# A change to a kernel

A Trainium2 kernel in Tile. Each change is traced through the code before it is run; then its result is given, and at the end why.

## The reference

~~~python
import numpy as np
def setup_inputs():
    batch, heads, seq, dim = 8, 8, 512, 64
    return {
        "q": np.random.randn(batch, heads, seq, dim).astype(np.float32),
        "k": np.random.randn(batch, heads, seq, dim).astype(np.float32),
    }
def reference(q: np.ndarray, k: np.ndarray) -> np.ndarray:
    scale = 1.0 / np.sqrt(q.shape[-1])
    return (np.einsum('bhqd,bhkd->bhqk', q, k) * scale).astype(np.float32)
import numpy as _np_drawn
_drawn = setup_inputs
def setup_inputs():
    _np_drawn.random.seed(56809997)
    return _drawn()
~~~

## The kernel

This version passes the check below.

~~~python
import concourse.bass as bass
import concourse.tile as tile
from concourse import bass_utils, mybir
def kernel_body(
    tc: tile.TileContext,
    q: bass.AP,
    k: bass.AP,
    out: bass.AP,
):
    nc = tc.nc
    B, H, S, D = q.shape
    scale = 1.0 / (D ** 0.5)
    P = 128
    Q = 32
    UNITS = B // 2
    G = H // 2
    M = P // (2 * H)
    R = S // M
    J = R // 2
    RO = 8
    U = S // RO
    JJ = J // RO
    PAIRS = RO
    ALL = 2 * B
    f32 = mybir.dt.float32
    bf16 = mybir.dt.bfloat16
    mult = mybir.AluOpType.mult
    names = ["ready", "zeroed", "pe", "next0", "next1", "act0", "act1", "dve0", "dve1"]
    sem = {name: nc.alloc_semaphore(name) for name in names}
    load_sems = [nc.alloc_semaphore(f"load{n}") for n in range(2 * UNITS)]
    parts = [load_sems[0]] + [nc.alloc_semaphore(f"load0_{n}") for n in range(1, 4)]
    store_sems = [nc.alloc_semaphore(f"store{n}") for n in range(3)]
    q_r = q.rearrange("(v b) (x s h) (m j) d -> v (s h m) (b x) (j d)", b=2, x=2, s=2, j=R)
    k_r = k.rearrange("(v b) (x s h) (m j) d -> v (s h m) (b x) (j d)", b=2, x=2, s=2, j=R)
    out_r = out.rearrange("(v b) (x s h) (u i) k -> v s b (h u) x (i k)", b=2, x=2, s=2, i=RO)
    bigs = [nc.alloc_sbuf_tensor(f"big{n}", [P, 2, RO, S], f32)[:] for n in range(3)]
    xb = nc.alloc_sbuf_tensor("xb", [P, 2 * UNITS, J, D, 2], bf16)[:]
    kT = nc.alloc_sbuf_tensor("kT", [P, 2 * G, S], bf16)[:]
    qz = nc.alloc_sbuf_tensor("qz", [P, 2 * G, RO, P], bf16)[:]
    pss = [nc.alloc_psum_tensor(f"ps{n}", [P, 2, S], f32)[:] for n in range(4)]
    xw = xb.rearrange("p n w d e -> p n (w d e)").bitcast(f32).rearrange(
        "p n (w d) -> p n w d", d=D)
    kw = kT.bitcast(f32)
    qw = qz.bitcast(f32)
    def xf(v):
        return bigs[(0, 1, 2, 1)[v]].rearrange("p x i k -> p (x i k)").rearrange(
            "p (x s c) -> p x s c", x=2, s=2)
    def store_buffer(g):
        return bigs[(0, 2, 1)[g % 3]]
    def rows(v, x):
        return (k_r, q_r)[x][v]
    def load(v, x):
        nc.sync.dma_start(out=xf(v)[:, x].rearrange("p s c -> p (s c)"), in_=rows(v, x)
                          ).then_inc(load_sems[2 * v + x], 16)
    def load_part(queue, n):
        dst = xf(0)[:, 0].rearrange("p s c -> p (s c)")[n:P:4]
        return queue.dma_start(out=dst, in_=rows(0, 0)[:, n]).then_inc(parts[n], 16)
    for n, queue in enumerate((nc.sync, nc.scalar)):
        tc.no_tile_sem_insts.add(load_part(queue, n).ins.name)
    tc.close()
    tc.compile()
    takers = ["act", "dve", "act", "act", "dve", "act", "dve", "act"]
    share = {who: takers.count(who) for who in ("act", "dve")}
    taken = [takers[:p + 1].count(takers[p]) for p in range(PAIRS)]
    for n in (2, 3):
        load_part(nc.sync, n)
    for n in range(1, 2 * (UNITS - 1)):
        load(n // 2, n % 2)
    nc.sync.sem_inc(sem["next0"], 1)
    for x in range(2):
        nc.sync.wait_ge(sem["ready"], 3 + x)
        load(UNITS - 1, x)
    for g in range(ALL):
        for who in ("act", "dve"):
            nc.sync.wait_ge(sem[f"{who}{g // 2 % 2}"], share[who] * (g % 2 + 1))
        nc.sync.dma_start(out=out_r[g // 4, g // 2 % 2, g % 2],
                          in_=store_buffer(g).rearrange("p x i k -> p x (i k)")
                          ).then_inc(store_sems[g % 3], 16)
        for later in ((1, 2) if g == 0 else (g + 2,)):
            if later < ALL:
                if later < 3:
                    nc.sync.wait_ge(sem["ready"], 4 + 2 * later)
                else:
                    nc.sync.wait_ge(store_sems[later % 3], later // 3 * 16)
                nc.sync.sem_inc(sem[f"next{later // 2 % 2}"], 1)
    for n in range(3):
        nc.sync.wait_ge(store_sems[n], 16 * len(range(n, ALL, 3)))
    for v in range(UNITS):
        for x in range(2):
            for part in [load_sems[2 * v + x]] if v or x else parts:
                nc.gpsimd.wait_ge(part, 16)
            for s in range(2):
                src = xf(v)[:, x, s]
                dst = xb[:, 2 * v + x]
                if x == 0:
                    src = src.rearrange("p (w e d) -> p w e d", e=2, d=D)
                    dst = dst[:, s * J // 2:(s + 1) * J // 2].rearrange("p w d e -> p w e d")
                else:
                    src = src.rearrange("p (jj e i d) -> p jj e i d", e=2, i=RO, d=D)
                    dst = dst.rearrange("p (i jj) d e -> p jj e i d", i=RO)[
                        :, s * JJ // 2:(s + 1) * JJ // 2]
                cast = nc.gpsimd.tensor_copy(out=dst, in_=src)
            cast.then_inc(sem["ready"], 1)
    pe = nc.tensor
    pe.wait_ge(sem["zeroed"], 2)
    with pe.Fori(0, ALL // 4):
        for t in range(4):
            two, r = divmod(t, 2)
            off = {1: ("act", 2 * share["act"]), 2: ("dve", 2 * share["dve"]), 3: ("next", 2)}
            for p in range(PAIRS):
                n, i = t * 2 + p // 4, p % 4 * 2
                ahead = (p + 4) % PAIRS
                of = t if p >= 4 else (t + 3) % 4
                for w in range(2):
                    if w == 0:
                        who = takers[ahead]
                        pe.wait_ge(sem[f"{who}{of // 2}"], of % 2 * share[who] + taken[ahead])
                    elif p == 0:
                        pe.wait_ge(sem[f"next{two}"], r + 1)
                    ins = pe.matmul(out=pss[p % 4][:, w, :], lhsT=qz[:, n, i + w], rhs=kT[:, n],
                                    start=True, stop=True)
                    if w == 0 and r == 1 and p in off:
                        ins.then_inc(sem[f"{off[p][0]}{1 - two}"], -off[p][1])
                ins.then_inc(sem["pe"], 1)
    def turn_keys(b, y):
        s = b % 2 * 2 * Q
        return nc.vector.transpose(
            out=kw[2 * y * Q:2 * (y + 1) * Q, b % 2 * G:(b % 2 + 1) * G].rearrange(
                "d g (m w) -> d w m g", w=J),
            in_=xw[s:s + 2 * Q, b // 2 * 2, :, y * Q:(y + 1) * Q])
    def turn_queries(b, y, h):
        s = (b % 2 * 2 + h) * Q
        d = (2 * y + h) * Q
        return nc.vector.transpose(
            out=qw[d:d + Q, b % 2 * G:(b % 2 + 1) * G, :, h * Q:(h + 1) * Q].rearrange(
                "d g i (m jj) -> d i jj m g", jj=JJ),
            in_=xw[s:s + Q, b // 2 * 2 + 1, :, y * Q:(y + 1) * Q].rearrange(
                "p (i jj) d -> p i jj d", i=RO))
    def steps(b):
        nc.vector.wait_ge(sem["ready"], b // 2 * 2 + 1)
        yield turn_keys(b, 0)
        yield turn_keys(b, 1)
        nc.vector.wait_ge(sem["ready"], b // 2 * 2 + 2)
        for y in range(2):
            for h in range(2):
                yield turn_queries(b, y, h)
    nc.vector.memset(qz, 0.0).then_inc(sem["zeroed"], 1)
    nc.vector.wait_ge(sem["zeroed"], 1)
    given = [("act1", 2 * share["act"]), ("dve1", 2 * share["dve"]), ("next1", 2)]
    for n, last in enumerate(steps(0)):
        if n < len(given):
            last.then_inc(sem[given[n][0]], given[n][1])
    last.then_inc(sem["zeroed"], 1)
    after = {(0, 1): 1, (0, 4): 1, (0, 6): 2, (1, 1): 2}
    coming = iter(())
    for pair in range(ALL * PAIRS):
        g, p = divmod(pair, PAIRS)
        o = store_buffer(g)[:, p // 4, p % 4 * 2:p % 4 * 2 + 2, :]
        ps = pss[pair % 4]
        if takers[p] == "act":
            nc.scalar.wait_ge(sem["pe"], pair + 1)
            freed = nc.scalar.mul(out=o, in_=ps, mul=scale)
        else:
            nc.vector.wait_ge(sem["pe"], pair + 1)
            freed = nc.vector.tensor_scalar(out=o, in0=ps, scalar1=scale, scalar2=None, op0=mult)
        freed.then_inc(sem[f"{takers[p]}{g // 2 % 2}"], 1)
        if p == 0 and g % 2 == 0 and g // 2 + 1 < 2 * UNITS:
            coming = steps(g // 2 + 1)
        for _ in range(after.get((g % 2, p), 0)):
            next(coming, None)
_INS = ['q', 'k']
_OUTS = [((8, 8, 512, 512), 'float32')]
def kernel(**inputs):
    import numpy as _np
    import concourse.bacc as _bacc
    import concourse.tile as _tile
    from concourse import mybir as _mybir
    from concourse.bass_utils import run_bass_kernel_spmd as _run
    nc = _bacc.Bacc("TRN2", target_bir_lowering=False, num_devices=1)
    arrays, args = {}, []
    for name in _INS:
        a = _np.ascontiguousarray(inputs[name])
        if a.dtype.kind in "iu":
            a = a.astype(_np.int64)
        arrays[f"in_{name}_dram"] = a
        args.append(nc.dram_tensor(f"in_{name}_dram", a.shape, _mybir.dt.from_np(a.dtype), kind="ExternalInput").ap())
    for i, (shape, dtype) in enumerate(_OUTS):
        dt = _mybir.dt.from_np(_np.dtype(dtype))
        args.append(nc.dram_tensor(f"out_{i}_dram", shape, dt, kind="ExternalOutput").ap())
    with _tile.TileContext(nc) as tc:
        kernel_body(tc, *args)
    r = _run(nc, [arrays], core_ids=[0])
    got = tuple(r.results[0][f"out_{i}_dram"] for i in range(len(_OUTS)))
    return got[0]
~~~

## The check

Each version is built for the chip and then run in the instruction-level simulator with its race detector on. The run must end, and the outputs must be finite and agree with the reference within bounds. A version can fail by a data race, a semaphore race, a deadlock, NaN or inf, wrong values, a read of memory that it has not written, or a refusal by the build. The simulator fills memory that was never written with NaN and refuses most reads of bytes that still belong to an earlier tile. Tile gives a tile its slot at its first write; tiles of one tag take their slots in the order in which the code first writes them, while other ready work may be reordered; a deadlock over slots is found when the kernel is built. The race detector takes semaphore waits and drains, with what follows from them, as order. Queue order serves between TensorE's matmuls and transposes, except in the row-tile case below; on another engine it does not order a compute instruction's write after an earlier compute instruction's read, whatever the distance. It also counts as data races, when nothing orders them, two engines on one PSUM bank and 32-partition quadrant, reads included; two matmuls from different row tiles of one tiling mode into one bank and quadrant; and two Pool instructions in which different Q7 cores both read or both write the same 16 partitions, the cores being counted from each operand's start partition. A wait on an engine's compute instruction covers its earlier compute instructions. Most reads of SBUF or PSUM bytes last written under another tensor's name are refused, padding included.

## Change 1, to the kernel above

~~~diff
--- before.py
+++ after.py
@@ -28,16 +28,15 @@
     names = ["ready", "zeroed", "pe", "next0", "next1", "act0", "act1", "dve0", "dve1"]
     sem = {name: nc.alloc_semaphore(name) for name in names}
     load_sems = [nc.alloc_semaphore(f"load{n}") for n in range(2 * UNITS)]
-    parts = [load_sems[0]] + [nc.alloc_semaphore(f"load0_{n}") for n in range(1, 4)]
+    halves = [load_sems[0], nc.alloc_semaphore("load0b")]
     store_sems = [nc.alloc_semaphore(f"store{n}") for n in range(3)]
-    q_r = q.rearrange("(v b) (x s h) (m j) d -> v (s h m) (b x) (j d)", b=2, x=2, s=2, j=R)
-    k_r = k.rearrange("(v b) (x s h) (m j) d -> v (s h m) (b x) (j d)", b=2, x=2, s=2, j=R)
+    out_0 = out.rearrange("b (h t x) (u i) k -> b t x h u (i k)", h=2, x=2, i=RO)
     out_r = out.rearrange("(v b) (x s h) (u i) k -> v s b (h u) x (i k)", b=2, x=2, s=2, i=RO)
     bigs = [nc.alloc_sbuf_tensor(f"big{n}", [P, 2, RO, S], f32)[:] for n in range(3)]
     xb = nc.alloc_sbuf_tensor("xb", [P, 2 * UNITS, J, D, 2], bf16)[:]
     kT = nc.alloc_sbuf_tensor("kT", [P, 2 * G, S], bf16)[:]
     qz = nc.alloc_sbuf_tensor("qz", [P, 2 * G, RO, P], bf16)[:]
-    pss = [nc.alloc_psum_tensor(f"ps{n}", [P, 2, S], f32)[:] for n in range(4)]
+    ps = nc.alloc_psum_tensor("ps", [P, RO, S], f32)[:]
     xw = xb.rearrange("p n w d e -> p n (w d e)").bitcast(f32).rearrange(
         "p n (w d) -> p n w d", d=D)
     kw = kT.bitcast(f32)
@@ -48,22 +47,24 @@
     def store_buffer(g):
         return bigs[(0, 2, 1)[g % 3]]
     def rows(v, x):
-        return (k_r, q_r)[x][v]
+        if v == 0:
+            return (k, q)[x][:2].rearrange("b g (m j) d -> (b g m) (j d)", j=R)
+        return (k, q)[x].rearrange(
+            "(v b) (x s h) (m j) d -> v (s h m) (b x) (j d)", b=2, x=2, s=2, j=R)[v]
     def load(v, x):
         nc.sync.dma_start(out=xf(v)[:, x].rearrange("p s c -> p (s c)"), in_=rows(v, x)
                           ).then_inc(load_sems[2 * v + x], 16)
-    def load_part(queue, n):
-        dst = xf(0)[:, 0].rearrange("p s c -> p (s c)")[n:P:4]
-        return queue.dma_start(out=dst, in_=rows(0, 0)[:, n]).then_inc(parts[n], 16)
-    for n, queue in enumerate((nc.sync, nc.scalar)):
-        tc.no_tile_sem_insts.add(load_part(queue, n).ins.name)
+    for s, queue in enumerate((nc.sync, nc.scalar)):
+        first_load = queue.dma_start(
+            out=xf(0)[:, 0, s], in_=rows(0, 0)[:, s * R * D // 2:(s + 1) * R * D // 2]
+        ).then_inc(halves[s], 16)
+        tc.no_tile_sem_insts.add(first_load.ins.name)
     tc.close()
     tc.compile()
-    takers = ["act", "dve", "act", "act", "dve", "act", "dve", "act"]
-    share = {who: takers.count(who) for who in ("act", "dve")}
-    taken = [takers[:p + 1].count(takers[p]) for p in range(PAIRS)]
-    for n in (2, 3):
-        load_part(nc.sync, n)
+    groups = [(0, 2, "dve"), (2, 3, "act"), (5, 3, "act")]
+    share = {"act": 4, "dve": 2}
+    def stored(n, tiles):
+        return sum(32 if g < 4 else 16 for g in range(n, tiles, 3))
     for n in range(1, 2 * (UNITS - 1)):
         load(n // 2, n % 2)
     nc.sync.sem_inc(sem["next0"], 1)
@@ -73,23 +74,30 @@
     for g in range(ALL):
         for who in ("act", "dve"):
             nc.sync.wait_ge(sem[f"{who}{g // 2 % 2}"], share[who] * (g % 2 + 1))
-        nc.sync.dma_start(out=out_r[g // 4, g // 2 % 2, g % 2],
-                          in_=store_buffer(g).rearrange("p x i k -> p x (i k)")
-                          ).then_inc(store_sems[g % 3], 16)
+        o = store_buffer(g).rearrange("p x i k -> p x (i k)")
+        if g < 4:
+            for x in range(2):
+                nc.sync.dma_start(out=out_0[g // 2, g % 2, x], in_=o[:, x]
+                                  ).then_inc(store_sems[g % 3], 16)
+        else:
+            nc.sync.dma_start(out=out_r[g // 4, g // 2 % 2, g % 2], in_=o
+                              ).then_inc(store_sems[g % 3], 16)
         for later in ((1, 2) if g == 0 else (g + 2,)):
             if later < ALL:
                 if later < 3:
                     nc.sync.wait_ge(sem["ready"], 4 + 2 * later)
                 else:
-                    nc.sync.wait_ge(store_sems[later % 3], later // 3 * 16)
+                    nc.sync.wait_ge(store_sems[later % 3], stored(later % 3, later))
                 nc.sync.sem_inc(sem[f"next{later // 2 % 2}"], 1)
     for n in range(3):
-        nc.sync.wait_ge(store_sems[n], 16 * len(range(n, ALL, 3)))
+        nc.sync.wait_ge(store_sems[n], stored(n, ALL))
     for v in range(UNITS):
         for x in range(2):
-            for part in [load_sems[2 * v + x]] if v or x else parts:
-                nc.gpsimd.wait_ge(part, 16)
+            if v or x:
+                nc.gpsimd.wait_ge(load_sems[2 * v + x], 16)
             for s in range(2):
+                if v == x == 0:
+                    nc.gpsimd.wait_ge(halves[s], 16)
                 src = xf(v)[:, x, s]
                 dst = xb[:, 2 * v + x]
                 if x == 0:
@@ -102,38 +110,45 @@
                 cast = nc.gpsimd.tensor_copy(out=dst, in_=src)
             cast.then_inc(sem["ready"], 1)
     pe = nc.tensor
+    waits, signals = {}, []
+    for i, rows_, who in groups:
+        waits[i] = (who, [w for _, _, w in groups[:groups.index((i, rows_, who)) + 1]].count(who))
+        signals.append(i + rows_ - 1)
+    per_half = {who: count // 2 for who, count in share.items()}
+    takes = {(0, 3): ("next", 2), (1, 3): ("dve", 2 * share["dve"]), (1, 6): ("act", 2 * share["act"])}
     pe.wait_ge(sem["zeroed"], 2)
     with pe.Fori(0, ALL // 4):
         for t in range(4):
             two, r = divmod(t, 2)
-            off = {1: ("act", 2 * share["act"]), 2: ("dve", 2 * share["dve"]), 3: ("next", 2)}
-            for p in range(PAIRS):
-                n, i = t * 2 + p // 4, p % 4 * 2
-                ahead = (p + 4) % PAIRS
-                of = t if p >= 4 else (t + 3) % 4
-                for w in range(2):
-                    if w == 0:
-                        who = takers[ahead]
-                        pe.wait_ge(sem[f"{who}{of // 2}"], of % 2 * share[who] + taken[ahead])
-                    elif p == 0:
+            for x in range(2):
+                before = (2 * t + x - 1) % 8
+                for i in range(RO):
+                    if i in waits:
+                        who, count = waits[i]
+                        pe.wait_ge(sem[f"{who}{before // 4}"], before % 4 * per_half[who] + count)
+                    elif x == 0 and i == 1:
                         pe.wait_ge(sem[f"next{two}"], r + 1)
-                    ins = pe.matmul(out=pss[p % 4][:, w, :], lhsT=qz[:, n, i + w], rhs=kT[:, n],
+                    ins = pe.matmul(out=ps[:, i], lhsT=qz[:, 2 * t + x, i], rhs=kT[:, 2 * t + x],
                                     start=True, stop=True)
-                    if w == 0 and r == 1 and p in off:
-                        ins.then_inc(sem[f"{off[p][0]}{1 - two}"], -off[p][1])
-                ins.then_inc(sem["pe"], 1)
+                    if i in signals:
+                        ins.then_inc(sem["pe"], 1)
+                    elif r == 1 and (x, i) in takes:
+                        name, count = takes[x, i]
+                        ins.then_inc(sem[f"{name}{1 - two}"], -count)
+    def inside(b):
+        return "g m" if b < 2 else "m g"
     def turn_keys(b, y):
         s = b % 2 * 2 * Q
         return nc.vector.transpose(
             out=kw[2 * y * Q:2 * (y + 1) * Q, b % 2 * G:(b % 2 + 1) * G].rearrange(
-                "d g (m w) -> d w m g", w=J),
+                f"d g (m w) -> d w {inside(b)}", w=J),
             in_=xw[s:s + 2 * Q, b // 2 * 2, :, y * Q:(y + 1) * Q])
     def turn_queries(b, y, h):
         s = (b % 2 * 2 + h) * Q
         d = (2 * y + h) * Q
         return nc.vector.transpose(
             out=qw[d:d + Q, b % 2 * G:(b % 2 + 1) * G, :, h * Q:(h + 1) * Q].rearrange(
-                "d g i (m jj) -> d i jj m g", jj=JJ),
+                f"d g i (m jj) -> d i jj {inside(b)}", jj=JJ),
             in_=xw[s:s + Q, b // 2 * 2 + 1, :, y * Q:(y + 1) * Q].rearrange(
                 "p (i jj) d -> p i jj d", i=RO))
     def steps(b):
@@ -151,23 +166,25 @@
         if n < len(given):
             last.then_inc(sem[given[n][0]], given[n][1])
     last.then_inc(sem["zeroed"], 1)
-    after = {(0, 1): 1, (0, 4): 1, (0, 6): 2, (1, 1): 2}
     coming = iter(())
-    for pair in range(ALL * PAIRS):
-        g, p = divmod(pair, PAIRS)
-        o = store_buffer(g)[:, p // 4, p % 4 * 2:p % 4 * 2 + 2, :]
-        ps = pss[pair % 4]
-        if takers[p] == "act":
-            nc.scalar.wait_ge(sem["pe"], pair + 1)
-            freed = nc.scalar.mul(out=o, in_=ps, mul=scale)
-        else:
-            nc.vector.wait_ge(sem["pe"], pair + 1)
-            freed = nc.vector.tensor_scalar(out=o, in0=ps, scalar1=scale, scalar2=None, op0=mult)
-        freed.then_inc(sem[f"{takers[p]}{g // 2 % 2}"], 1)
-        if p == 0 and g % 2 == 0 and g // 2 + 1 < 2 * UNITS:
-            coming = steps(g // 2 + 1)
-        for _ in range(after.get((g % 2, p), 0)):
-            next(coming, None)
+    count = 0
+    for g in range(ALL):
+        for x in range(2):
+            for i, rows_, who in groups:
+                count += 1
+                engine = nc.scalar if who == "act" else nc.vector
+                engine.wait_ge(sem["pe"], count)
+                o, src = store_buffer(g)[:, x, i:i + rows_], ps[:, i:i + rows_]
+                if who == "act":
+                    freed = engine.mul(out=o, in_=src, mul=scale)
+                else:
+                    freed = engine.tensor_scalar(out=o, in0=src, scalar1=scale, scalar2=None,
+                                                 op0=mult)
+                freed.then_inc(sem[f"{who}{g // 2 % 2}"], 1)
+            if x == 0 and g % 2 == 0 and g // 2 + 1 < 2 * UNITS:
+                coming = steps(g // 2 + 1)
+            for _ in range(2 if (g % 2, x) != (1, 1) else 0):
+                next(coming, None)
 _INS = ['q', 'k']
 _OUTS = [((8, 8, 512, 512), 'float32')]
 def kernel(**inputs):
~~~

### Trace

1. Hunks, with constants R=64, J=32, JJ=4, G=4, M=8, U=64, UNITS=4, ALL=16.
- `parts` becomes two `halves`; `q_r`, `k_r` go; `out_0` is added.
- Four `pss` become one `ps` of [128, 8, 512] fp32.
- `rows(0, x)` gets a layout `(b g m) (j d)`; the first load is two column halves, on sync and scalar.
- `groups`, `share` = act 4, dve 2, and `stored` are new.
- Tiles g<4 are stored by two DMAs; waits on `store_sems` use `stored`.
- GpSimd waits on `halves[s]` before each cast of (0,0).
- The PE loop gets new waits, signals and decrements.
- Transposes use `g m` for b<2.
- The evacuation loop has three groups per half and a new placement of `next(coming)`.

2. PSUM. `ps` is 8×512×4 = 16384 bytes per partition, exactly the 8 banks of 2 KiB given in the Trainium skill, "PSUM — Partial Sum Buffer". Each `ps[:, i]` is one bank, written with `start=True, stop=True`. Vector reads banks 0-1; Scalar reads 2-4 and 5-7, so the two readers never share a bank. Both engines may read PSUM; the fp32 outputs go to SBUF.

3. First loads. `rows(0,0)` is [128, 4096]; a half is `R*D//2` = 2048 columns. `xf(0)[:,0,s]` has 8192/4 = 2048 columns. Shapes agree. Each half has its own semaphore, and the cast of s waits for 16 on `halves[s]`. `load_sems[0]` has no other incrementer, since `load` starts at n=1. The removed four-part wait is fully replaced.

4. Layout, v=0. Partition = b·64 + g·8 + m, free = (j, d). `turn_keys(b,y)` reads partitions b·64..+64; within the 32-block h, the index is g'·8+m with head = 4h+g'. The output order `d w g m` has g outer, m inner: it matches. For v≥1 the partition is (s h m) and the free axis holds (b x)(j d), 4×... sizes: s=2, h=2, m=8 give 32 partitions-worth, with (b x)=4 runs of 4096. This is a [32, 4, 4096] source, so the element order into [128, 4096] puts partition = (s h m)·4 + (b x); the old `[n:P:4]` confirms it. Partition = s·64 + h·32 + m·4 + (b x): m outer, g=(b x) inner, matching `m g`. Index b//2 is the unit, and `b < 2` is exactly unit 0.

5. Output mapping, g<4. In step b, slot n = b%2·4 + g'. The matmul of tile t, half x uses n = 2t+x, so b = g//2, g' = 2(g%2)+x. Output partition = h·64 + u, head = 4h + 2t' + x with t' = g%2. `out_0` splits heads as `(h t x)` = 4h+2t+x and is indexed `[g//2, g%2, x]`, leaving [2, 64, 4096] against `o[:, x]` [128, 4096]. Batch and head agree. The row order `(u i)` is unchanged. Off-diagonal blocks of `qz` remain those of the memset.

6. Store counts. `stored(0,3)`=32 (g=0), `stored(1,4)`=32, `stored(2,5)`=32, `stored(0,6)`=64, `stored(1,7)`=48. Final: n=0 gives 32+32+4·16=128. Could a later DMA fill the count? The wait for `later`=g+2 follows store g and concerns store g−1; no newer store on that semaphore is issued yet. Both DMAs are waited for as a full 32.

7. PE waits. `waits` = {0:(dve,1), 2:(act,1), 5:(act,2)}, `signals` = [1,4,7], `per_half` = act 2, dve 1. Half number hf = 2t+x; halves 0-3 increment `…0`, halves 4-7 `…1`.
- hf=0: before=7; dve1≥4, act1≥7, act1≥8. First trip: `given` sets act1=8, dve1=4, carried by `turn_keys(0,0)` and `(0,1)`. Met.
- hf=1: dve0≥1, act0≥1, ≥2: the evacuations of half 0, banks 0-1, 2-4, 5-7.
- hf=4: dve0≥4, act0≥7, ≥8. hf=5: dve1≥1, act1≥1, ≥2.
Every bank's overwrite waits for its previous reader. `pe` gains 3 per half; `count` runs to 96 in the same order, and the signal sits on each group's last matmul.

8. Decrements, at t=1 (on `…1`) and t=3 (on `…0`): next −2 at (0,3), dve −4 at (1,3), act −8 at (1,6). Indices 3 and 6 are not in `signals`, so the `elif` is reached. At t=1, next1, dve1, act1 go from 2, 4, 8 to 0. PE's own waits on them at hf=0 come earlier.

9. Is a decrement ordered against sync's waits? At t=3, dve0 and act0 drop in hf=7. Sync waits for act0≥8, dve0≥4 at g=1, then increments next1 for `later`=3. PE waits next1≥2 at t=3, x=0, i=1. The two increments come from `later`=2 (g=0) and 3 (g=1), provided next1 was zeroed first. That orders sync's waits before the decrements. For t=1 of a later trip (tile 5): next0≥2 comes from `later`=4, 5, issued at g=2, 3, after sync's waits on `…1` for g=3.

10. Is the next decrement ordered before the following increments? First trip, t=1: next1 −2 on matmul (x=0, i=3) of tile 1. Sync increments next1 for `later`=2 at g=0, after waiting act0≥4, dve0≥2 (tile 0 evacuated) and ready≥8. Tile 0's evacuation does not follow any matmul of tile 1. The passing code has the same shape: decrement at tile 1, p=3, increment at g=0. The wait affected is next1≥1 at t=2, which PE meets after its decrement: the value is 2−2+1 in either order, so only sync's increment can meet it. Whether the decrement has landed when the wait is evaluated: PE waits act0≥7 at t=2, i=2 only, but dve0≥4 at i=0 follows `pe` from (1,1) of tile 1, a matmul after (0,3); matmuls complete in order per the same skill page. Ordered before i=1.

11. dve1 −4 at tile 1 (1,3): the next increment is Vector's in hf=4, after `pe` from a later matmul; the next PE wait dve1≥1 is at hf=5. Matmul (hf=4, i=2) waits act0≥7, which follows signal (1,4), later than (1,3). act1 −8 at (1,6): hf=4, i=5 waits act0≥8, following signal (1,7). Sync's wait on `…1` at g=2 comes after g=1's wait act0≥8, which follows (1,7) and so both decrements. Closed.

12. Transposes. For even g, two steps after x=0, two after x=1, two after (g+1, 0): six in all, the full generator. `steps(b+1)` overwrites slots last read by tiles of b−1; Vector's wait on `pe` at tile g, x=0 covers them. Readers: the first matmul of tile g+2 waits dve count 4, from Vector's evacuation of (g+1, x=1), queued after all six transposes; a wait on an engine's compute instruction covers its earlier compute instructions. Deadlock check: `steps(1)` needs ready≥2 only; ready for unit 3 depends on loads gated by ready≥3, 4, independent of PE.

13. Store-buffer writes. Vector's first write of tile g follows signal i=1, which waits on `next`; Scalar's follow later signals. bigs[0] for g=0 follows `zeroed`≥2, after ready≥2.

14. Forecast. No fault is found. The riskiest new accesses are the `qz` and `kT` overwrites, closed by Vector's wait on `pe` at tile g, x=0 for the old readers and by the `dve` wait at i=0 for the next ones, and the late decrements, closed by `pe.wait_ge` on act counts 7 and 8. The version is expected to pass.

Verdict before the run: it passes the check (chance of passing: 80 in 100).

### Result

The version passed the check.

## Why change 1 passed

A near version failed with a semaphore race:

~~~text
SemaphoreRace: PE (I-260) waits for semaphore $104 next1 >= 1 but is not ordered after PE (I-255) (decremented it to 0), which can make it false again: on hardware the wait may pass before that, after it, or never.
~~~

From that version to this one:

~~~diff
--- before.py
+++ after.py
@@ -116,5 +116,5 @@
         signals.append(i + rows_ - 1)
     per_half = {who: count // 2 for who, count in share.items()}
-    takes = {(0, 3): ("act", 2 * share["act"]), (1, 3): ("dve", 2 * share["dve"]), (1, 6): ("next", 2)}
+    takes = {(0, 3): ("next", 2), (1, 3): ("dve", 2 * share["dve"]), (1, 6): ("act", 2 * share["act"])}
     pe.wait_ge(sem["zeroed"], 2)
     with pe.Fori(0, ALL // 4):
~~~

The weakest place is PE's `pe.wait_ge(sem[f"next{two}"], r + 1)` at t=2, x=0, i=1. It asks for next1 ≥ 1, and next1 holds at least 2 until tile 1's decrement of 2 lands. The message gives the rule: a wait must be ordered after a decrement ahead of it that can make it false again, and a place behind it on PE's queue did not count as order. The Trainium skill, "PSUM — Partial Sum Buffer", agrees that an update attached to a matmul fires at completion and that matmuls complete in program order.

One wait of tile 2 stands before this one: dve0 ≥ 4 at i=0. It follows Vector's evacuation of tile 1, x=1, which waited for the `pe` signal on matmul (1,1). It therefore covers matmuls up to (1,1).

`(0, 3): ("next", 2)` lies inside that cover. The near version's `(1, 6): ("next", 2)` lies after (1,1). I-255 is matmul (1,6) of tile 1, the only place that lowers next1 there, and I-260 stands for the wait at i=1 of tile 2, PE's only wait for next1 ≥ 1. There the stale 2 could meet the wait before Sync frees the store buffer (not run on a chip).

The original kernel decremented at p=3, covered by the dve wait on pair 4. Here `dve` at (1,3) and `act` at (1,6) are covered by act0 ≥ 7 and act0 ≥ 8.

The trace in hindsight. Step 10 decided it: it tied the wait next1 ≥ 1 to dve0 ≥ 4, which follows signal (1,1), later than (0,3). The near version's race shows this was the real risk. One detail of step 8 is false, without effect on the forecast: at hf=0 PE waits on dve1, act1 and next0, while its waits on next1 stand in tiles 2 and 3. Step 14 did not rank this wait first; it named the `qz` and `kT` overwrites and the late `dve` and `act` decrements. Step 4 inferred the element order of the [32, 4, 4096] load from the old `[n:P:4]` slice. The pass settles, in the simulator only, that order and the `g m` layout with `out_0` of steps 4 and 5.

To carry over. When a change moves a semaphore decrement to another matmul, find the next wait on that semaphore, PE's own included, and check that an earlier wait traces back to a signal on a matmul issued after the decrement.
